# A change to a kernel

A Trainium2 kernel in raw Bass. Each change is traced through the code before it is run; then its result is given, and at the end why.

## The inputs

From the reference program:

~~~python
D_MODEL = 1024
BATCH = 1
SEQ = 256
DEPTH = 1
SB_HEADS = 8
SB_HEAD_DIM = 64
MLA_HEADS = 8
QK_NOPE_DIM = 64
QK_ROPE_DIM = 32
V_HEAD_DIM = 64
Q_LORA_RANK = 256
KV_LORA_RANK = 128
SB_WIDTH = SB_HEADS * SB_HEAD_DIM
MLA_WIDTH = MLA_HEADS * V_HEAD_DIM
D_MIX = SB_WIDTH + MLA_WIDTH
IN_COLS = 3 * SB_WIDTH + Q_LORA_RANK + KV_LORA_RANK + QK_ROPE_DIM
D_FF = 2816
CONV_WIDTH = 3
PLE_DIM = 256
Q_BLOCK = 128
ROPE_THETA = 10000.0
NORM_EPS = 1e-6
MAX_POS_OFFSET = 4096
CHUNK = 64
D_MIX_2 = D_MODEL
C_CONV = D_MIX_2 // 4
CONV_WIDTH_2 = 31
N_HEADS = 8
HEAD_DIM = 64
D_ATT = N_HEADS * HEAD_DIM
D_Q_LAT = 256
D_KV_LAT = 128
IDX_HEADS = 8
IDX_DIM = 64
TOPK_MAX = 256
C_POOL = D_MIX_2 // 4
POOL_WINDOWS = (2, 4, 8, 16)
POOL_GROUP = C_POOL // 4
N_GROUPS = 4
EXPERTS_PER_GROUP = 8
N_EXPERTS = N_GROUPS * EXPERTS_PER_GROUP
D_EXPERT = 512
MOE_BLOCK = 128
EPS = 1e-6
IN_SPLITS = (C_CONV, C_CONV, D_Q_LAT, D_KV_LAT, IDX_HEADS * IDX_DIM, IDX_DIM, IDX_HEADS, C_POOL)
def setup_inputs(seed=0):
    out = dict(first_inputs(seed))
    for name, value in second_inputs(seed + 1).items():
        if name != "x":
            out[name + "_2"] = value
    return out
def setup_inputs(seed=0):
    import zlib
    import numpy as np
    out = dict(_drawn_inputs(seed))
    spreads = {}
    factors = {'conv_b': 6.183,
     'g_ple_gate': 5.526,
     'b_ple_gate': 8.0,
     'norm1_g_2': 8.0,
     'conv_b_2': 52.749,
     'conv_ln_g_2': 8.0,
     'conv_ln_b_2': 50.986,
     'q_norm_g_2': 8.0,
     'kv_norm_g_2': 8.0,
     'w_uq_2': 3.159,
     'w_uk_2': 3.061,
     'pool_scale_2': 5.623,
     'norm2_g_2': 5.33,
     'router_g_b_2': 8.0,
     'router_e_b_2': 8.0}
    for name, (base, spread) in spreads.items():
        noise = np.random.default_rng([zlib.crc32(name.encode()), seed]).standard_normal(out[name].shape)
        drawn = base * np.exp(spread * noise) if base else spread * noise
        out[name] = __import__('jax').numpy.asarray(drawn.astype(out[name].dtype))
    for name, factor in factors.items():
        out[name] = (out[name] * factor).astype(out[name].dtype)
    return out
~~~

## The kernel

This version passes the check below. Parts that the changes do not touch are left out, as marked.

~~~python
import math
import concourse.bass as bass
from concourse import mybir
from contextlib import ExitStack
import numpy as np
F32 = mybir.dt.float32
F32R = mybir.dt.float32r
I32 = mybir.dt.int32
ALU = mybir.AluOpType
ACT = mybir.ActivationFunctionType
# ... lines 11 to 17 stand in the diff
GONE = -3.4e38
OUTSIDE = -3.0e38
COLS = [
    ("g_pre_mix", 8), ("g_q_lat", 2), ("g_kv_lat", 1), ("g_grp", 8), ("g_post_mix", 8), ("g_pre_ffn", 8),
    ("conv_w", 132), ("conv_b", 44), ("g_post_ffn", 8), ("g_ple_gate", 8), ("b_ple_gate", 8), ("g_post_ple", 8),
# ... lines 23 to 30 left out
CONSTS = [("ident", 128), ("ntri", 128), ("ones", 128), ("rcount", 512), ("freq", 1), ("sign", 1), ("rev", 16), ("iota", 32)]
# ... lines 32 to 36 left out
STREAMS = ["win", "wqkv", "wo", "wup", "wdown", "wple", "wgate", "modw", "win2", "wsm2", "wout2", "exps"]
class Queue:
    def __init__(self, sem, serial=False):
        self.sem, self.count, self.items, self.serial = sem, 0, [], serial
    def __call__(self, fn, *waits, inc=1):
        if self.serial and self.count:
            waits += ((self.sem, self.count),)
        waits = tuple(list(w) if isinstance(w, list) else w for w in waits)
        self.items.append((waits, fn, self.sem if inc else None, 1))
        self.count += 1 if inc else 0
        return (self.sem, self.count)
    def dma(self, fn, sem, value, *waits):
        self.items.append((waits, fn, sem, 16))
        return (sem, value)
    def emit(self, eng):
        seen = {}
        def wait(w):
            if w is None:
# ... lines 55 to 59 left out
            sem, v = w
            if v > seen.get(id(sem), 0):
                eng.wait_ge(sem, v)
                seen[id(sem)] = v
        for waits, fn, sem, by in self.items:
            for w in waits:
                wait(w)
            ins = fn(eng)
            if sem is not None:
                ins.then_inc(sem, by)
def build(nc, A, out):
    with ExitStack() as ctx:
        def sb(name, shape, dt=F32):
            return ctx.enter_context(nc.sbuf_tensor(name, shape, dt))
        def sem(name):
            return ctx.enter_context(nc.semaphore(name))
        ring = sb("ring", [128, RING * SLOT])
        xT = sb("xT", [128, 2048])
        with nc.sbuf_tensor("fr_h", [128, 2048], F32R) as fr_h:
            pass
        hT = sb("hT", [128, 2048])
        sq = sb("sq", [128, 2048])
        yT = sb("yT", [128, 2048])
        with nc.sbuf_tensor("fr", [128, 17408], F32R) as fr:
            pass
        ar = sb("ar", [128, 17408])
        cols = sb("cols", [128, NCOLS])
        con = sb("con", [128, NCON])
# ... lines 88 to 94 stand in the diff
        sp = Queue(None)
        s_ring = [sem(f"s_ring{i}") for i in range(RING)]
        s_out = sem("s_out")
        def load(name, dst, src, *waits):
            return sp.dma(lambda e: e.dma_start(dst, src), sem(f"s_{name}"), 16, *waits)
# ... lines 100 to 107 left out
        def bank(b, lo=0, hi=512):
            return ps[:, b, lo:hi]
        uses = [0] * RING
        freed = [None] * RING
        turn = [0]
# ... lines 113 to 121 stand in the diff
                self.i = i
                uses[i] += 1
# ... lines 124 to 129 stand in the diff
                    freed[self.i] = token
        def stream(name, j, n=SLOT, extra=None):
            return Slot(A[name][j][:, 0:n], n, extra)
        read = [None] * 8
        nextb = [0]
# ... lines 135 to 138 left out
        def mm(o, l, r, start, stop, *waits, inc=0):
            return pe(lambda e: e.matmul(o, l, r, start=start, stop=stop, skip_group_check=True), *waits, inc=inc)
        def chain(o, pairs, *waits, first=True):
            n = len(pairs)
            for k, p in enumerate(pairs):
                t = mm(o, p[0], p[1], first and k == 0, k == n - 1, list(waits) if k == 0 else None,
                       p[2] if len(p) > 2 else None, inc=int(k == n - 1))
# ... lines 146 to 148 left out
        def a_fn(o, i, f, *w, **kw):
            return act(lambda e: e.activation(o, i, f, **kw), *w)
        def v_copy(o, i, *w):
            return dve(lambda e: e.tensor_copy(o, i), *w)
        def v_tt(o, a, b, op, *w):
            return dve(lambda e: e.tensor_tensor(o, a, b, op), *w)
        def v_ts(o, a, s1, s2, op0, op1, *w):
            if op1 is None:
# ... lines 157 to 162 left out
        d_cols = load("cols", cols[:, :], A["cols"])
        d_x = [load(f"x{i}", xT[:, 1024 * i:1024 * i + 1024], A["xT"][:, 1024 * i:1024 * i + 1024]) for i in range(2)]
        w_q = stream("win", 0)
        d_con = load("con", con[:, :], A["con"])
        pos_i = ar[:, 15360:15360 + S].bitcast(I32)
        d_pos = load("pos", pos_i, A["pos"])
        ident, ntri, ones = cn("ident"), cn("ntri"), cn("ones")
        eps = misc[:, 0:1]
        t_eps = dve(lambda e: e.memset(misc[:, 0:1], EPS))
        def norm_scale(src, nt, dim, which, *waits, at=0, b=None):
            t = a_fn(sq[:, at:at + nt * S], src, ACT.Square, *waits)
            b = take() if b is None else b
            t = chain(bank(b, 0, S), [(ones, tile(sq, k, at)) for k in range(nt)], t, read[b], d_con)
            r = rb[:, which, :]
            t = a_fn(sd[:, which, :], bank(b, 0, S), ACT.Sqrt, t, t_eps, bias=eps, scale=1.0 / dim)
            read[b] = t
            return r, dve(lambda e: e.reciprocal(r, sd[:, which, :]), t)
        def apply_norm(dst, src, gain, nt, r, t_r, *waits, at=0):
            out_t = []
            for k in range(nt):
                out_t.append(v_stt(tile(dst, k, at), tile(src, k), gain(k), r, ALU.mult, ALU.mult, t_r, d_cols, *waits))
            return out_t
        class Norm:
            def __init__(self, which, b):
                self.which, self.b, self.n, self.t = which, b, 0, None
                a_fn(misc[:, 2:3], eps, ACT.Sqrt, t_eps)
            def square(self, i, src, *waits):
                return a_fn(sq[:, i * 512:(i + 1) * 512], src, ACT.Square, self.t if i == 0 else None, *waits)
            def add(self, i, tok):
                for n in range(2):
                    k = 2 * i + n
                    self.t = mm(bank(self.b, 0, S), ones, tile(sq, k), k == 0, k == 7, tok, read[self.b] if k == 0 else None,
                                d_con, inc=int(n == 1))
            def end(self):
                r, d = rb[:, self.which, :], sd[:, self.which, :]
                read[self.b] = t = a_fn(d, bank(self.b, 0, S), ACT.Sqrt, self.t, t_eps, bias=eps, scale=1.0 / 1024)
                return r, dve(lambda e: e.reciprocal(r, d), t)
        def residual(src_banks, gain, r, t_r, nb, fill=()):
            nx = Norm(1, nb)
            out, sqd = [], []
            for i, b in enumerate(src_banks):
# ... lines 204 to 216 left out
        sA, sB, wT = 3072, 4608, 6144
# ... lines 218 to 228 left out
        def spread_cond(*waits):
            c = ar[:, cond:cond + 256]
            t = pool(lambda e: e.memset(c, 0.0), *waits)
# ... lines 232 to 241 left out
        def tiles_of(w, m, nt=8, ncol=512, width=128, src=None, toks=None, at=0):
            src, toks = (hT, th) if src is None else (src, toks)
# ... lines 244 to 253 left out
        for name, add, dst in (("sin", 0.0, sinT), ("cos", 0.25, cosT)):
# ... lines 255 to 280 left out
        for i, dst in enumerate((sinT, cosT)):
# ... lines 282 to 302 left out
        read[1] = t_rc = v_ts(rcol, ps[:, 1, 0:2], 1.0 / 128, None, ALU.mult, None, t)
# ... lines 304 to 314 left out
        def weighted(i, src, v, t_src, t_vv, obank):
            for par in range(2):
# ... lines 317 to 320 left out
                t = mm(o[:, 128:256], ar[:, v + 512 + 64 * h:v + 512 + 64 * h + 64], src[:, par * 384 + 256:par * 384 + 384],
                       False, True, inc=1)
# ... lines 323 to 330 left out
        def sb_scores(i):
            b = 2 * (i % 2)
            for par in range(2):
# ... lines 334 to 337 left out
                t = mm(ps[:, b + par, 256:384], ar[rows, k0 + 128:k0 + 256], ar[rows, q0 + 128:q0 + S],
                       False, True, inc=1)
# ... lines 340 to 389 left out
        chain(bank(bq, 0, S), tiles_of(w, 0, ncol=448), w.ready, read[bq])
        t1 = chain(bank(bq, S, 512), tiles_of(w, 128, ncol=448))
        chain(bank(bk, 0, S), tiles_of(w, 256, ncol=448), read[bk])
# ... lines 393 to 395 left out
        read[bq] = t1 = v_tt(by(lat[:, 0:512], S), by(bank(bq), S), wide(rx0, 2), ALU.mult, t1, t_rx)
        read[bk] = tk = v_tt(lat[:, 512:768], bank(bk, 0, S), rx0, ALU.mult, t2)
# ... lines 398 to 401 left out
        read[bkr] = tb
# ... lines 403 to 471 left out
        read[OB[1]] = a_copy(oT[:, 512:1024], bank(OB[1]), pv_done[3])
        t_osb.append(read[OB[1]])
        def softmax_heads(score_pair, mask_pair, scale, v, t_vv, bufs, small, fill=None):
# ... lines 475 to 500 left out
            def part2(i):
                b = 2 * (i % 2)
                s = sbuf[i % 2]
                for par in range(2):
                    for n, lo in ((0, 0), (1, 128), (2, 256)):
                        x = s[:, par * 384 + lo:par * 384 + lo + 128]
                        o = ps[:, b + par, n * 128:n * 128 + 128]
                        t = pe(lambda e, x=x, o=o: e.transpose(o, x, ident), ptok[i], read[b], read[b + 1],
                               inc=int(par == 1 and n == 2))
# ... lines 510 to 584 left out
        def split(src, hi, lo, low, *waits):
            t = a_copy(hi, src, *waits)
            return low(lo, src, hi.bitcast(F32), ALU.subtract, t)
        wp_n, wp_free = [0], [None] * 4
        def weight_parts(src, low, *waits):
# ... lines 590 to 593 left out
            return i, h, l, split(src, h, l, low, wp_free[i], tx if i >= 2 else None, *waits)
# ... lines 595 to 651 left out
        for j in range(6):
            nk = 4 if j < 5 else 2
            w = stream("wdown", j, nk * 1024)
            for k in range(nk):
                f = 4 * j + k
                fh, fl = tile(fr, f, FH), tile(fr, f, FL)
                for m in range(8):
                    if m % 4 == 0:
                        i, wh, wl, t_w = weight_parts(w.ap(k * 1024 + 128 * m, 512), p_tt if k == 3 and m else v_tt, w.ready)
# ... lines 661 to 663 left out
                    t = mm(o, wl[:, c], fh, False, f == 21, inc=int(m % 4 == 3 or (f == 21 and m % 2 == 1)))
# ... lines 665 to 676 left out
        th = apply_norm(hT, xT, lambda k: col("g_ple_gate", k), 8, r, t_r)
        pT, eT = 0, 512
        d_p = sp.dma(lambda e: e.dma_start(ar[:, pT:pT + 512], A["pT"]), sem("s_p"), 16, t)
        w = stream("wple", 0, 2048)
        nextb[0] = 0
        t_e = []
        for i in range(4):
            b = take()
            for n in range(2):
                t = chain(bank(b, n * S, n * S + S), [(w.ap(k * 1024 + 256 * i + 128 * n, 128), tile(ar, k, pT)) for k in range(2)],
                          w.ready, d_p, read[b])
# ... lines 688 to 692 left out
        for j in range(2):
            w = stream("wgate", j)
            for i in range(2):
                b = take() % 4
                chain(bank(b, 0, S), tiles_of(w, 256 * i), w.ready, read[b])
                t = chain(bank(b, S, 512), tiles_of(w, 256 * i + 128))
                c = 2 * j + i
                for n in range(2):
                    t1 = a_fn(tile(yT, 2 * c + n), bank(b, n * S, n * S + S), ACT.Sigmoid, t, bias=col("b_ple_gate", 2 * c + n))
                read[b] = t1
                y = yT[:, 512 * c:512 * c + 512]
                t1 = v_tt(y, y, ar[:, eT + 512 * c:eT + 512 * c + 512], ALU.mult, t1, t_e[c])
                tts.append(t1)
                if sqd is not None:
# ... lines 707 to 712 left out
        for i in range(4):
            for n in range(2):
                k = 2 * i + n
                t = v_stt(tile(yT, k), tile(yT, k), col("g_post_ple", k), r, ALU.mult, ALU.mult, t_r, tts)
            o, y = xT[:, i * 512:(i + 1) * 512], yT[:, i * 512:(i + 1) * 512]
            t = p_tt(o, o, y, ALU.add, t)
            t_x.append(t)
# ... lines 720 to 726 stand in the diff
            o = []
            for k in range(8):
                o.append(v_ts(tile(hT, k), tile(hT, k), mod[:, 8 * part_shift + k:8 * part_shift + k + 1], None, ALU.add, None, th[k]))
            return o
# ... lines 731 to 737 stand in the diff
        t_ut = p_tt(ut, ones, ntri, ALU.add, t_x)
        th = modulated(1, 0, "norm1_g", r_x)
        w = stream("win2", 0)
        chain(bank(0, 0, S), tiles_of(w, 0), w.ready, read[0])
# ... lines 742 to 746 left out
        read[1] = tg = a_fn(gate, bank(1), ACT.Sigmoid, t, t_x)
        upad = ar[:, up:up + 572].rearrange("p (c t) -> p c t", t=286)
        read[0] = t_u = v_tt(upad[:, :, 30:286], by(bank(0), S), by(gate, S), ALU.mult, tg, t, t_z)
        acc = [ar[:, cacc + S * c:cacc + S * c + S] for c in range(2)]
        t_c = [v_ts(acc[0], upad[:, 0, 0:S], col("conv_k2", 0), col("conv_b2", 0), ALU.mult, ALU.add, t_u, d_cols)]
        for k in range(1, 31):
            t_c[0] = v_stt(acc[0], upad[:, 0, k:k + S], col("conv_k2", k), acc[0], ALU.mult, ALU.add, t_c[0])
        t_c.append(a_fn(acc[1], upad[:, 1, 0:S], ACT.Identity, t_u, d_cols, scale=col("conv_k2", 31), bias=col("conv_b2", 1)))
        t_cp = {}
        def taps(lo, hi):
            for k in range(lo, hi):
                o = ar[:, wT + S * (k % 6):wT + S * (k % 6) + S]
                t = a_fn(o, upad[:, 1, k:k + S], ACT.Copy, t_cp.get(k - 6), scale=col("conv_k2", 31 + k))
                t_c[1] = t_cp[k] = p_tt(acc[1], acc[1], o, ALU.add, t, t_c[1])
        taps(1, 11)
        w = stream("win2", 1)
        t_qi = []
        for j in range(2):
            b = 2 + j
            chain(bank(b, 0, S), tiles_of(w, 256 * j), w.ready, read[b])
# ... lines 767 to 770 left out
        w.free(t)
        w = stream("win2", 2)
        t = chain(ps[0:72, 4, 0:S], tiles_of(w, 0, width=72), w.ready, read[4])
        ki, wit = ar[:, kiT:kiT + S], ar[64:72, wiT:wiT + S]
# ... lines 775 to 781 stand in the diff
        t_sc = None
        t_relu = {}
        for i in range(4):
            b = 2 * (i % 2)
            for par in range(2):
                rows, m = slice(64 * par, 64 * par + 64), qi + S * i
                mm(ps[:, b + par, 0:128], ar[rows, m:m + 128], ki[rows, 0:128], True, True, t_qi, t_ki, read[b], read[b + 1])
                t = mm(ps[:, b + par, 128:384], ar[rows, m + 128:m + 256], ki[rows, 0:256], True, True, inc=1)
            rl = ar[:, rel + 768 * (i % 2):rel + 768 * (i % 2) + 768]
            t = a_fn(as2(rl), two(b), ACT.Relu, t, t_relu.get(i - 2))
            read[b] = read[b + 1] = t
            taps(25 + i, 26 + i)
            for par in range(2):
                h = 2 * i + par
                tn = []
                for lo, hi, c in ((0, 128, 0), (128, 384, 1)):
                    o = ar[:, score + lo:score + hi]
                    x = rl[:, par * 384 + lo:par * 384 + hi]
                    s_ = wi[:, 8 * c + h:8 * c + h + 1]
                    if h == 0:
                        tn.append(v_ts(o, x, s_, 0.0, ALU.mult, ALU.add, t, t_wi))
                    else:
                        tn.append(v_stt(o, x, s_, o, ALU.mult, ALU.add, t, t_sc))
# ... lines 805 to 807 left out
        def row_scale(b, nt, at, dim, c, *waits):
            for j in range(2):
                for k in range(nt):
                    o = at + k * S + 128 * j
                    t = mm(ps[:, b, j:j + 1], sq[:, o:o + 128], ones[:, 0:1], j == 0 and k == 0, k == nt - 1, *waits,
                           inc=int(j == 1 and k == nt - 1))
            return row_root(b, dim, c, t)
        def row_root(b, dim, c, t):
            m = misc[:, c:c + 4]
            read[b] = t = a_fn(m[:, 0:2], ps[:, b, 0:2], ACT.Sqrt, t, t_eps, bias=eps, scale=1.0 / dim)
            return m[:, 2:4], dve(lambda e: e.reciprocal(m[:, 2:4], m[:, 0:2]), t)
        def over_rows(b, r, *waits):
            for j in range(2):
                t = mm(bank(b, 128 * j, 128 * j + 128), r[:, j:j + 1].broadcast_to([128, 128]), ident, True, True, *waits, inc=j)
# ... lines 822 to 826 left out
        read[4] = t1 = a_copy(yT[:, 0:512], bank(4), t1)
        tq = a_fn(sq[:, 0:512], yT[:, 0:512], ACT.Square, t1)
        read[6] = tk = a_copy(yT[:, 512:768], bank(6, 0, S), t2)
        tk2 = a_fn(sq[:, 512:768], yT[:, 512:768], ACT.Square, tk)
        w_u = stream("win2", 3, 2048)
# ... lines 832 to 839 stand in the diff
        t = over_rows(5, rq, t_rq, read[5])
        t_cq = []
        for k in range(2):
            t_cq.append(v_stt(tile(ar, k, cqn), tile(yT, k), col("q_norm", k), bank(5, 0, S), ALU.mult, ALU.mult, t, t1))
        read[5] = t_cq[-1]
        t = over_rows(0, rk_, t_rk, read[0])
        read[0] = t_ckv = v_stt(ar[:, ckvn:ckvn + S], yT[:, 512:768], col("kv_norm"), bank(0, 0, S), ALU.mult, ALU.mult, t, tk)
        t_mu = chain(bank(1, 0, S), [(ones, tile(ar, k, cacc)) for k in range(2)], t_c, read[1])
        mu = rb[:, 0, :]
        read[1] = t = a_copy(mu, bank(1, 0, S), t_mu, scale=1.0 / 256)
        cvec = ar[:, cacc:cacc + 512]
        t_d = p_tt(by(cvec, S), by(cvec, S), wide(mu, 2), ALU.subtract, t)
        t_dq = a_fn(sq[:, 768:1280], cvec, ACT.Square, t_d)
        UQ, UK, UV, RW = 0, 1024, 2048, 2560
        w = stream("wsm2", 0, 3104)
        t_qu, t_qa = [], []
        for j in range(2):
            b = 4 if j == 0 else 6
            for n in range(2):
                t = chain(bank(b, n * S, n * S + S),
# ... lines 860 to 866 stand in the diff
                h = 2 * i + par
                t = chain(bank(b, par * S, par * S + S), [(w.ap(UK + 128 * h, 128), tile(ar, i, qu), t_qu[i // 2])], read[b])
            read[b] = a_copy(ar[:, qabs + 512 * i:qabs + 512 * i + 512], bank(b), t)
            t_qa.append(read[b])
        t_vd = []
        for j in range(2):
            b = (7, 5)[j]
            t = chain(bank(b), [(ar[:, ckvn + 128 * j:ckvn + 128 * j + 128], w.ap(UV, 512), t_ckv)], read[b])
            read[b] = a_copy(ar[:, vd + 512 * j:vd + 512 * j + 512], bank(b), t)
            t_vd.append(read[b])
        rw, pw = ar[:, rwo:rwo + 288], ar[:, pwo:pwo + 256]
        pool(lambda e: e.tensor_copy(rw, w.mem[:, RW:RW + 288]), w.ready)
        t_rw = pool(lambda e, w=w: e.tensor_copy(pw, w.mem[:, RW + 288:RW + 544]), w.ready)
        w.free([t, t_rw])
        t = over_rows(1, rc, t_rc, read[1])
        read[1] = t_dn = v_tt(by(cvec, S), by(cvec, S), wide(bank(1, 0, S), 2), ALU.mult, t, t_d)
        t_mix = []
        for c in range(2):
            t_mix.append(a_fn(tile(yT, c), acc[c], ACT.Silu, t_dn, t_cq, scale=col("ln_g", c), bias=col("ln_b", c)))
        sc = ar[:, score:score + 384]
        far = ar[0:64, score:score + 384].rearrange("p (c t) -> p c t", t=64)[:, 1:6:4, :]
        t = dve(lambda e: e.memset(far, OUTSIDE), t_sc)
# ... lines 889 to 895 stand in the diff
                tw[c] = dve(lambda e, x=x, m=m: e.max(m, x), tw[c])
            for c, (lo, hi) in enumerate(((0, 128), (128, 384))):
                x, m = wk[:, lo:hi], m8[:, 8 * c:8 * c + 8]
                tw[c] = dve(lambda e, x=x, m=m: e.match_replace(x, m, x, GONE), tw[c])
# ... lines 900 to 903 left out
        t2 = p_tt(pview(p2, 2)[:, :, 16:272], puv[:, :, 16:272], puv[:, :, 15:271], ALU.add, t_pu)
# ... lines 905 to 910 left out
        for lo, src, c in ((0, p2, 0), (64, p4, 0), (0, p8, 1), (64, p16, 1)):
            o = ar[lo:lo + 64, pmx + S * c:pmx + S * c + S]
            s_ = ar[lo:lo + 64, src + 16:src + 272]
            rco = CON["rcount"][0] + S * c
# ... lines 915 to 921 stand in the diff
        rw3 = rw.rearrange("p (k n) -> p k n", n=36)
        t_rwg = p_tt(rwg.rearrange("p (k n) -> p k n", n=36), rw3,
                     gc.rearrange("p (k o) -> p k o", o=1).broadcast_to([128, 8, 36]), ALU.mult, t_rw, t_gc, t_u)
        rbias = ar[:, rbo:rbo + 36]
        def dsa_scores(i, b):
            for par in range(2):
# ... lines 928 to 930 left out
                t = mm(ps[:, b + par, 128:384], ar[:, q + 128:q + 256], ar[:, ckvn:ckvn + 256], True, True, inc=1)
            return t
        def dsa_mask(i, b, s, t, t_free):
            m2 = ma.rearrange("p (o n) -> p o n", o=1).broadcast_to([128, 2, 384])
            t = v_tt(as2(s), two(b), m2, ALU.add, t, t_free, t_ma)
            read[b] = read[b + 1] = t
            return t
        w_2 = [stream("wout2", j) for j in range(2)]
        mixed, started = [None] * 8, set()
        def wout2(i, ks, last=False):
            b = 4 + i
            for n in range(2):
                for k in ks:
                    t = mm(bank(b, n * S, n * S + S), w_2[i // 2].ap(k * 512 + 256 * (i % 2) + 128 * n, 128), tile(yT, k),
                           b not in started, last and k == ks[-1], w_2[i // 2].ready, mixed[k], read[b],
                           inc=int(n == 1 and k == ks[-1]))
                    started.add(b)
            return t
        def dsa_fill(i):
            if i == 0:
                for k in range(8):
                    t = mm(ps[:, 4, 0:36], sh[:, k:k + 1].broadcast_to([128, 128]), rw3[:, k, :], k == 0, k == 7,
                           t_mod, t_rw, read[4], inc=int(k == 7))
                read[4] = v_tt(rbias, ps[:, 4, 0:36], col("router_b", 0, 36), ALU.add, t, d_cols)
                t_rb.append(read[4])
            elif i == 1:
                for c in range(2):
                    t = chain(bank(5, S * c, S * c + S), [(pw[:, 128 * c:128 * c + 128], tile(ar, c, pmx), t_pm)], t_rw, read[5])
                t_arena.append(t)
                for c in range(2):
                    mixed[c] = t_mix[c]
                    mixed[6 + c] = a_fn(tile(yT, 6 + c), bank(5, S * c, S * c + S), ACT.Copy, t, t_dn, scale=col("pool_scale", c))
# ... lines 963 to 967 left out
        t_rb, t_arena = [], []
        OB = (6, 7)
        t_at = []
        for j, t in enumerate(softmax_heads(dsa_scores, dsa_mask, 0.125, vd, t_vd,
                              [[pair(o, i) for i in range(2)] for o in (sA, wT)], small, dsa_fill)):
# ... lines 973 to 979 stand in the diff
            for n in range(2):
                k = 2 * i + n
                for j in range(2):
                    o = k * S + 128 * j
                    mm(ps[:, LG, 36 * j:36 * j + 36], xT[:, o:o + 128], rwg[:, 36 * k:36 * k + 36], k == 0 and j == 0, k == 7,
                       tt[k], t_rwg, read[LG])
                for j in range(2):
                    o = k * S + 128 * j
                    t = mm(ps[:, ST, j:j + 1], sq[:, o:o + 128], ones[:, 0:1], k == 0 and j == 0, k == 7, sqd[i], read[ST],
                           inc=int(n == 1 and j == 1))
            return t
        for i in range(4):
# ... lines 992 to 995 left out
                k = 2 * i + n
                tt.append(v_stt(tile(xT, k), bank(b, n * S, n * S + S), mod[:, 16 + k:17 + k], tile(xT, k), ALU.mult, ALU.add, t, t_mod))
            read[b] = tt[-1]
            sqd.append(a_fn(sq[:, i * 512:(i + 1) * 512], xT[:, i * 512:(i + 1) * 512], ACT.Square, tt[-1], t_rc))
# ... lines 1000 to 1006 stand in the diff
                k = 4 * (n % 2) + c
                x = xT[:, k * S + 128 * (n // 2):k * S + 128 * (n // 2) + 128]
                t = pe(lambda e, b=b, c=c, x=x: e.transpose(ps[:, b, 128 * c:128 * c + 128], x, ident), read[b], tt[k],
                       inc=int(c == 3))
            read[b] = a_fn(yT[:, 512 * n:512 * n + 512], bank(b), ACT.Copy, t, t_rh, t_lg, scale=r_h[:, n // 2:n // 2 + 1])
            t_h2.append(read[b])
        go = 80
        lg = ar[:, 0:72].rearrange("p (j n) -> p j n", n=36)
        def alloc(n):
            nonlocal go
            o = ar[:, go:go + 2 * n].rearrange("p (j n) -> p j n", n=n)
            go += 2 * n
# ... lines 1019 to 1022 left out
        def bc(m, n):
            return m.broadcast_to([128, 2, n])
        def first_max(p, n, t):
            m, t = rmax(p, t)
            k = alloc(n)
            t1 = v_tt(k, p, bc(m, n), ALU.is_equal, t)
            rv = cn("rev")[:, 0:n].rearrange("p (o n) -> p o n", o=1).broadcast_to([128, 2, n])
            t1 = v_tt(k, k, rv, ALU.mult, t1)
            m2, t1 = rmax(k, t1)
            return m, k, v_tt(k, k, bc(m2, n), ALU.is_equal, t1), t
        t = [v_stt(lg[:, j, :], ps[:, LG, 36 * j:36 * j + 36], r_h[:, j:j + 1], rbias, ALU.mult, ALU.add, t_lg, t_rh, t_rb, t_arena)
             for j in range(2)]
        read[LG] = t
        gm, goh, t, t_gm = first_max(lg[:, :, 0:4], 4, t)
        dg = alloc(4)
        t_dg = v_tt(dg, lg[:, :, 0:4], bc(gm, 4), ALU.subtract, t_gm)
        t_dg = a_fn(dg, dg, ACT.Exp, t_dg)
        def four(ap):
            return ap.rearrange("p j (g e) -> p j g e", e=8)
        def over(ap):
            return ap.rearrange("p j (o e) -> p j o e", o=1).broadcast_to([128, 2, 4, 8])
        gex = goh.rearrange("p j (g o) -> p j g o", o=1).broadcast_to([128, 2, 4, 8])
        pick, el = alloc(32), alloc(8)
        t = v_tt(four(pick), four(lg[:, :, 4:36]), gex, ALU.mult, t)
# ... lines 1047 to 1053 left out
        t = v_tt(msk, oh1, oh2, ALU.add, t)
        M = alloc(32)
        tM = v_tt(four(M), gex, over(msk), ALU.mult, t)
        key = alloc(32)
        t_k1 = v_ts(key, M, -1000.0, 1000.0, ALU.mult, ALU.add, tM)
        rk = 1
        m0, m1_ = M[:, 0, :], M[:, 1, :]
# ... lines 1061 to 1085 stand in the diff
        v_tt(oh2, oh2, bc(de, 8), ALU.mult, t2, t_oh2, t)
        gat = alloc(8)
        t2 = v_tt(gat, oh1, oh2, ALU.add, (dve.sem, dve.count))
# ... lines 1089 to 1114 stand in the diff
                for c in range(4):
# ... lines 1116 to 1123 stand in the diff
                    x = ps[:, b, 128 * c:128 * c + 128]
                    if n:
                        t1 = a_fn(o, x, ACT.Identity, t, t_used.get(g - 2), t_gc, scale=gc[:, k:k + 1], bias=sh[:, k:k + 1])
                    else:
# ... lines 1128 to 1137 stand in the diff
                    w = stream("exps", j, extra=more.get(j))
                    for kk_ in range(2):
                        k = 2 * s_ + kk_
                        for q in range(4):
                            t = mm(ps[32 * q:32 * q + 32, hbk, :], sq[:, x0 + 128 * k + 32 * q:x0 + 128 * k + 32 * q + 32],
                                   w.ap(1024 * q + 512 * kk_, 512), k == 0, k == 7, w.ready, t_xg[g], read[hbk],
# ... lines 1144 to 1150 stand in the diff
            if g + 1 < NE // 4:
                gather(g + 1)
            for k in range(4):
                t = pe(lambda e, k=k: e.transpose(ps[:, 0, 128 * k:128 * k + 128], ar[:, av + 128 * k:av + 128 * k + 128], ident),
                       t_av, read[0], inc=int(k == 3))
# ... lines 1156 to 1166 stand in the diff
                               w.ap(1024 * q + 512 * n, 512), k == 0, k == 3, w.ready, t_aT, read[2 + n],
                               inc=int(n == 1 and q == 3))
                w.free(t)
            p_w2 = t
            read[2] = ty0 = a_copy(ar[:, ysb:ysb + 512], bank(2), t, p_cmb)
            read[3] = ty1 = v_copy(ar[:, ysb + 512:ysb + 1024], bank(3), t, p_cmb)
            for m in range(8):
                t = mm(ps[:, YB[m // 2], (m % 2) * S:(m % 2) * S + S], ar[:, ysb + 128 * m:ysb + 128 * m + 128],
                       ar[:, st:st + S], g == 0 and m % 2 == 0, g == NE // 4 - 1, ty0, ty1, t_st, read[YB[m // 2]],
                       inc=int(m == 7))
            p_cmb = t
        def add_experts(t):
            tt = []
            for i, b in enumerate(YB):
# ... lines 1181 to 1187 left out
        main = (pe, act, dve, pool, sp)
        others = [Queue(sem(f"o_{n}")) for n in ("pe", "act", "dve")]
        o_ring = [sem(f"o_ring{i}") for i in range(RING)]
        def overflow(pe, act, dve, sp):
            uses, freed, turn = [0] * RING, [None] * RING, [0]
            def slot(j):
                i = turn[0] % RING
                turn[0] += 1
                uses[i] += 1
                dst = ring[:, i * SLOT:(i + 1) * SLOT]
                return i, sp.dma(lambda e: e.dma_start(dst, A["exps"][j]), o_ring[i], 16 * uses[i], freed[i])
            def omm(o, l, r, start, stop, *waits, inc=0):
                return pe(lambda e: e.matmul(o, l, r, start=start, stop=stop, skip_group_check=True), *waits, inc=inc)
            rd = [None] * 8
            gT, grow, gbc, oa, sl = 1024, 1536, 2048, 2560, 4608
            t = dve(lambda e: e.scalar_tensor_tensor(out=G, in0=key, scalar=32.0, in1=G, op0=ALU.is_ge, op1=ALU.mult))
            for j in range(2):
                t2 = pe(lambda e, j=j: e.transpose(ps[0:32, 0, 128 * j:128 * j + 128], G[:, j, :], ident), t, inc=j)
# ... lines 1206 to 1208 left out
            for n in range(4):
                for c in range(4):
                    y = yT[:, 512 * n + 128 * c:512 * n + 128 * c + 128]
                    t = pe(lambda e, n=n, c=c, y=y: e.transpose(ps[:, n, 128 * c:128 * c + 128], y, ident),
                           rd[0] if n == 0 else None, inc=int(c == 3))
                for c in range(4):
                    k = 4 * (n % 2) + c
                    o, x = hT[:, k * S + 128 * (n // 2):k * S + 128 * (n // 2) + 128], ps[:, n, 128 * c:128 * c + 128]
                    t_gT = rd[n] = act(lambda e, o=o, x=x, k=k: e.activation(o, x, ACT.Identity, scale=gc[:, k:k + 1],
                                                                          bias=sh[:, k:k + 1]), t)
            t_gr, t_gb, t_a2, t_sl = [None] * 2, [None] * 2, [None] * 2, [None] * 2
            for ex in range(NE):
                p, q = ex % 2, ex % 4
                gr = ar[0:32, grow + S * p:grow + S * p + S]
                ic = con[0:32, CON["ident"][0] + ex:CON["ident"][0] + ex + 1]
                t = dve(lambda e, gr=gr, ic=ic: e.tensor_scalar(gr, gTt, ic, None, ALU.mult), t_gT, t_gr[p])
                gb = ar[:, gbc + S * p:gbc + S * p + S]
                t_gr[p] = t = omm(bank(3, 0, S), ones[0:32, :], gr, True, True, t, rd[3], inc=1)
                rd[3] = t_gbc = act(lambda e, gb=gb: e.activation(gb, bank(3, 0, S), ACT.Copy), t, t_gb[p])
                acts = []
                hs = []
                for hbk in range(2):
                    for s_ in range(4):
                        i, rdy = slot(12 * (ex // 4) + 4 * hbk + s_)
                        for m in range(4):
                            for kk_ in range(2):
                                k = 2 * s_ + kk_
                                o = i * SLOT + 1024 * q + 512 * kk_ + 128 * m
                                t = omm(ps[:, m // 2, (m % 2) * S:(m % 2) * S + S] if hbk == 0 else
                                        ps[:, 2 if m < 2 else 3, (m % 2) * S:(m % 2) * S + S],
                                        ring[:, o:o + 128], tile(hT, k), k == 0 and m % 2 == 0, k == 7,
# ... lines 1240 to 1242 left out
                for m in range(4):
# ... lines 1244 to 1248 left out
                    t1 = dve(lambda e, s2=s2, a_=a_, m=m, c=c: e.tensor_tensor(a_, s2, ps[:, 2 + m // 2, c:c + S], ALU.mult), t1, t_a2[p])
# ... lines 1250 to 1267 left out
        ends = [(q.sem, q.count) for q in (pe, act, dve, pool)]
# ... lines 1269 to 1271 left out
        def branch(mine, over):
            def run(e):
# ... lines 1274 to 1276 left out
                with e.If_ne(reg, 0):
                    for s_, n in ends:
                        e.wait_ge(s_, n)
# ... lines 1280 to 1318 left out
def lay_out(I):
# ... lines 1320 to 1326 left out
    A["pos"] = np.ascontiguousarray(np.broadcast_to(L["positions"].astype(np.int32).reshape(1, S), (128, S)))
    def c128(v):
        return v.reshape(-1, 128).T
    parts = {
# ... lines 1331 to 1341 left out
        "router_b": np.broadcast_to(np.concatenate([L["router_g_b_2"], L["router_e_b_2"].reshape(-1)])[None], (128, 36)),
    }
    A["cols"] = np.ascontiguousarray(np.concatenate([parts[n] for n, _ in COLS], 1))
    assert A["cols"].shape == (128, NCOLS)
# ... lines 1346 to 1348 left out
    rc = np.zeros((128, 512), np.float32)
    for c in range(2):
        for half in range(2):
            rc[64 * half:64 * half + 64, S * c:S * c + S] = 1.0 / np.minimum(n, (2, 4, 8, 16)[2 * c + half])
    consts = {
        "ident": np.eye(128), "ntri": -(j[:, None] >= j[None, :]).astype(np.float32), "ones": np.ones((128, 128)),
        "rcount": rc, "freq": inv[j % 16][:, None], "sign": np.where(j % 32 < 16, -1.0, 1.0)[:, None],
        "rev": np.broadcast_to(16.0 - np.arange(16), (128, 16)), "iota": np.broadcast_to(np.arange(32.0), (128, 32)),
# ... lines 1357 to 1365 left out
    qkv = np.zeros((1, 128, SLOT), np.float32)
# ... lines 1367 to 1380 left out
    sm = np.zeros((1, 128, SLOT), np.float32)
# ... lines 1382 to 1386 left out
    for g in range(4):
        lo = 64 * (g % 2)
        sm[0, lo:lo + 64, 2848 + 128 * (g // 2) + lo:2848 + 128 * (g // 2) + lo + 64] = L["pool_w_2"][g]
# ... lines 1390 to 1392 left out
    ex = np.empty((NE // 4, 12, 128, 4, 1024), np.float32)
    for i, nm in enumerate(("exp_w1_2", "exp_w3_2")):
        w = L[nm].reshape(NE // 4, 4, 4, 2, 128, 512)
        ex[:, 4 * i:4 * i + 4] = w.transpose(0, 2, 4, 1, 3, 5).reshape(NE // 4, 4, 128, 4, 1024)
    ex[:, 8:12] = L["exp_w2_2"].reshape(NE // 4, 4, 4, 128, 1024).transpose(0, 2, 3, 1, 4)
    A["exps"] = ex.reshape(3 * NE, 128, SLOT)
    return A
# ... lines 1400 to 1406 stand in the diff
        arrays[f"in_{name}"] = a
        aps[name] = nc.dram_tensor(f"in_{name}", a.shape, mybir.dt.from_np(a.dtype), kind="ExternalInput").ap()
    out = nc.dram_tensor("out_0", (128, 2048), F32, kind="ExternalOutput").ap()
    build(nc, aps, out)
# ... lines 1411 to 1413 left out
~~~

## The check

Each version is built for the chip and then run in the instruction-level simulator with its race detector on. The run must end, and the outputs must be finite and agree with the reference within bounds. A version can fail by a data race, a semaphore race, a deadlock, NaN or inf, wrong values, a read of memory that it has not written, or a refusal by the build. The simulator fills memory that was never written with NaN and refuses most reads of bytes that still belong to an earlier tile.

## Change 1, to the kernel above

~~~diff
--- before.py
+++ after.py
@@ -11,7 +11,7 @@
 AX = mybir.AxisListType
 S = 256
 NE = 32
-RING = 6
+RING = 7
 SLOT = 4096
 EPS = 1e-6
 BIG = 1e30
@@ -88,7 +88,7 @@
         flag = sb("flag", [128, 1], I32)
         rb = sb("rb", [128, 2, S])
         sd = sb("sd", [128, 2, S])
-        misc = sb("misc", [128, 384])
+        misc = sb("misc", [128, 304])
         ps = ctx.enter_context(nc.psum_tensor("ps", [128, 8, 512], F32))
         pe, act, dve = (Queue(sem(f"s_{n}")) for n in ("pe", "act", "dve"))
         pool = Queue(sem("s_pool"), serial=True)
@@ -113,9 +113,14 @@
         class Slot:
             def __init__(self, src, n, extra=None):
                 if extra is not None:
-                    at, name, waits = extra
-                    self.i, self.mem = None, ar[:, at:at + n]
-                    self.ready = load(name, self.mem, src, waits)
+                    name, places, waits = extra
+                    self.i, self.parts, s_, lo = None, [], sem(f"s_{name}"), 0
+                    for c, dst in enumerate(places):
+                        hi = lo + dst.shape[1]
+                        self.ready = sp.dma(lambda e, dst=dst, lo=lo, hi=hi: e.dma_start(dst, src[:, lo:hi]), s_, 16 * c + 16,
+                                            waits)
+                        self.parts.append((lo, hi, dst))
+                        lo = hi
                     return
                 i = turn[0] % RING
                 turn[0] += 1
@@ -124,6 +129,10 @@
                 dst = self.mem = ring[:, i * SLOT:i * SLOT + n]
                 self.ready = sp.dma(lambda e: e.dma_start(dst, src), s_ring[i], 16 * uses[i], freed[i])
             def ap(self, lo, n):
+                if self.i is None:
+                    for a, b, m in self.parts:
+                        if a <= lo and lo + n <= b:
+                            return m[:, lo - a:lo - a + n]
                 return self.mem[:, lo:lo + n]
             def free(self, token):
                 if self.i is not None:
@@ -720,7 +729,7 @@
             nx.add(i, nx.square(i, o, t))
         r_x = nx.end()
         def modulated(part_scale, part_shift, gain, r_x):
-            gc = misc[:, 320:328]
+            gc = misc[:, 64:72]
             t_g = v_stt(gc, mod[:, 8 * part_scale:8 * part_scale + 8], 1.0, col(gain, 0, 8), ALU.add, ALU.mult, t_mod)
             r, t_r = r_x
             th = apply_norm(hT, xT, lambda k: gc[:, k:k + 1], 8, r, t_r, t_g)
@@ -731,7 +740,7 @@
         up, cacc, ctmp, qi, kiT, wiT = 0, 576, 1088, 1600, 2624, 2880
         cqn, ckvn, qu, qabs, vd, score = 3136, 3648, 3904, 4928, 6976, 8000
         rel, work, madd, p2, p4, p8, p16 = 8384, 9920, 10304, 10688, 11232, 11776, 12048
-        pu, pmx, sA, wT, rwo, pwo, rbo, utri = 12320, 12864, 13376, 14912, 16448, 16736, 16992, 17028
+        pu, pmx, sA, wT, rwo, pwo, rbo, utri = 12320, 12864, 13376, 14912, 16448, 16736, 17244, 17280
         t_z = pool(lambda e: e.memset(ar[:, up:up + 576], 0.0), t_x)
         t_z3 = pool(lambda e: e.memset(ar[:, p2:pu + 544], 0.0), t_x)
         ut = ar[:, utri:utri + 128]
@@ -775,7 +784,7 @@
         a_copy(ki[0:64, :], ps[0:64, 4, 0:S], t)
         t_wt = a_copy(wit, ps[64:72, 4, 0:S], t, scale=512 ** -0.5)
         read[4] = t_ki = a_copy(ki[64:128, :], ps[0:64, 4, 0:S], t)
-        wi = misc[:, 336:352]
+        wi = misc[:, 80:96]
         for j in range(2):
             t = mm(ps[:, 5, 8 * j:8 * j + 8], wit[:, 128 * j:128 * j + 128], ident[64:72, 64:72], True, True, t_wt, read[5], inc=j)
         read[5] = t_wi = a_copy(wi, ps[:, 5, 0:16], t)
@@ -832,8 +841,8 @@
         for j in range(2):
             t = chain(bank(7, S * j, S * j + S), tiles_of(w_u, 128 * j, ncol=256), w_u.ready, read[7])
             if j == 0:
-                rq, t_rq = row_scale(5, 2, 0, 256, 372, tq, read[5])
-                rk_, t_rk = row_scale(0, 1, 512, 128, 376, tk2, read[0])
+                rq, t_rq = row_scale(5, 2, 0, 256, 116, tq, read[5])
+                rk_, t_rk = row_scale(0, 1, 512, 128, 120, tk2, read[0])
         w_u.free(t)
         puv = ar[:, pu:pu + 544].rearrange("p (c t) -> p c t", t=272)
         read[7] = t_pu = a_copy(puv[:, :, 16:272], by(bank(7), S), t, t_z3)
@@ -860,7 +869,7 @@
                           [(w.ap(UQ + k * 512 + 256 * j + 128 * n, 128), tile(ar, k, cqn), t_cq[k]) for k in range(2)], w.ready, read[b])
             read[b] = a_copy(ar[:, qu + 512 * j:qu + 512 * j + 512], bank(b), t)
             t_qu.append(read[b])
-        rc, t_rc = row_scale(1, 2, 768, 256, 380, t_dq, read[1])
+        rc, t_rc = row_scale(1, 2, 768, 256, 124, t_dq, read[1])
         for i in range(4):
             b = (7, 5, 4, 6)[i]
             for par in range(2):
@@ -889,7 +898,7 @@
         wk = ar[:, work:work + 384]
         t = v_copy(wk, sc, t)
         tw = [t, t]
-        m8 = misc[:, 352:368]
+        m8 = misc[:, 96:112]
         for rnd in range(8):
             for c, (lo, hi) in enumerate(((0, 128), (128, 384))):
                 x, m = wk[:, lo:hi], m8[:, 8 * c:8 * c + 8]
@@ -915,7 +924,7 @@
             tpm.append(p_tt(o, s_, con[lo:lo + 64, rco:rco + S], ALU.mult, t16, d_con))
         pmv = by(ar[:, pmx:pmx + 512], S)
         t_pm = p_tt(pmv, pmv, puv[:, :, 16:272], ALU.subtract, tpm)
-        gc = misc[:, 304:312]
+        gc = misc[:, 48:56]
         t_gc = v_stt(gc, mod[:, 32:40], 1.0, col("norm2_g", 0, 8), ALU.add, ALU.mult, t_mod)
         sh = mod[:, 24:32]
         rwg = ar[:, ctmp:ctmp + 288]
@@ -973,7 +982,7 @@
             read[OB[j]] = a_copy(yT[:, 512 + 512 * j:1024 + 512 * j], bank(OB[j]), t, t_ckv)
             mixed[2 + 2 * j] = mixed[3 + 2 * j] = read[OB[j]]
             t_at.append(read[OB[j]])
-        t_arena += [t, t_at, t_c, t_pm]
+        t_arena += [t, t_at, t_c, t_pm, t_pu, t_d]
         LG, ST = 0, 1
         tt, t_lg, sqd = [], None, []
         def tile_sums(i):
@@ -1000,7 +1009,7 @@
             if i:
                 t_lg = tile_sums(i - 1)
         t_lg = tile_sums(3)
-        r_h, t_rh = row_root(ST, 1024, 384 - 16, t_lg)
+        r_h, t_rh = row_root(ST, 1024, 112, t_lg)
         t_h2 = []
         for n, b in enumerate((2, 3, 4, 5)):
             for c in range(4):
@@ -1061,25 +1070,27 @@
         chain(ps[:, rk, 0:32], [(ut, m0)], tM, t_ut, read[rk])
         t_rk0 = chain(ps[:, rk, 32:64], [(ones, m0), (ut, m1_)])
         t_rk = chain(ps[:, rk, 64:96], [(ones, m0), (ones, m1_)])
-        S_, SG = 1024, 3072
+        S_, SG = 512, 1024
         key2 = key.rearrange("p j n -> p (j n)")
         t_key = v_tt(key2, key2, ps[:, rk, 0:64], ALU.add, t_k1, t_rk)
         iota = cn("iota").rearrange("p (o c) -> p o c", o=1)
-        sel = ar[:, S_:S_ + 2048].rearrange("p (j n) -> p j n", j=2)
-        selg = ar[:, SG:SG + 2048].rearrange("p (j n) -> p j n", j=2)
-        t_S = {}
-        def choose(lo, hi):
+        t_S, t_SG, t_taken, t_turned = {}, {}, {}, {}
+        def choice(base, g):
+            o = base + 256 * (g % 2)
+            return ar[:, o:o + 256].rearrange("p (j n) -> p j n", j=2)
+        def choose(g):
+            t_S[g] = []
             for j in range(2):
-                o = sel[:, j, 32 * lo:32 * hi].rearrange("p (e c) -> p e c", c=32)
-                kb = key[:, j, lo:hi].rearrange("p (e o) -> p e o", o=1).broadcast_to([128, hi - lo, 32])
-                t_S[lo, j] = v_tt(o, kb, iota.broadcast_to([128, hi - lo, 32]), ALU.is_equal, t_key)
-        choose(0, 4)
+                o = choice(S_, g)[:, j, :].rearrange("p (e c) -> p e c", c=32)
+                kb = key[:, j, 4 * g:4 * g + 4].rearrange("p (e o) -> p e o", o=1).broadcast_to([128, 4, 32])
+                t_S[g].append(v_tt(o, kb, iota.broadcast_to([128, 4, 32]), ALU.is_equal, t_key, t_taken.get(g - 2),
+                                   t_SG.get(g - 2)))
+        choose(0)
         gs = alloc(1)
         t1 = dve(lambda e: e.tensor_reduce(gs[:, :, 0], dg, AX.X, ALU.add), t_dg)
         de = alloc(1)
         t2 = v_tt(de, m2, m1, ALU.subtract, t_m1, t_m2)
         t2 = a_fn(de, de, ACT.Exp, t2)
-        choose(4, 32)
         den = alloc(1)
         t1 = v_stt(den, de, 1.0, gs, ALU.add, ALU.mult, t1, t2)
         t1 = dve(lambda e: e.reciprocal(den, den), t1)
@@ -1089,26 +1100,30 @@
         t2 = v_tt(gat, gat, bc(den, 8), ALU.mult, t1, t2)
         G = alloc(32)
         tG = v_tt(four(G), gex, over(gat), ALU.mult, t2)
-        assert go <= 1024
+        assert go <= 512
         mxc = alloc(1)
         t = dve(lambda e: e.tensor_reduce(mxc[:, 0, :], ps[:, rk, 64:96], AX.X, ALU.max), t_rk)
         read[rk] = t
         t_flag = v_ts(flag[:, :], mxc[:, 0, :], 32.0, None, ALU.is_gt, None, t)
-        t_SG = []
-        for j in range(2):
-            o = selg[:, j, :].rearrange("p (e c) -> p e c", c=32)
-            x = sel[:, j, :].rearrange("p (e c) -> p e c", c=32)
-            gb = G[:, j, :].rearrange("p (e o) -> p e o", o=1).broadcast_to([128, 32, 32])
-            t_SG.append(pool(lambda e, o=o, x=x, gb=gb: e.tensor_tensor(o, x, gb, ALU.mult), tG, t_S[0, j], t_S[4, j]))
+        def weigh(g):
+            t_SG[g] = []
+            for j in range(2):
+                o, x = (choice(base, g)[:, j, :].rearrange("p (e c) -> p e c", c=32) for base in (SG, S_))
+                gb = G[:, j, 4 * g:4 * g + 4].rearrange("p (e o) -> p e o", o=1).broadcast_to([128, 4, 32])
+                t_SG[g].append(pool(lambda e, o=o, x=x, gb=gb: e.tensor_tensor(o, x, gb, ALU.mult), tG, t_S[g],
+                                    t_turned.get(g - 2)))
+        weigh(0)
         YB = (4, 5, 6, 7)
-        more = {4: (7936, "more0", t_arena), 5: (12032, "more1", t_arena)}
-        sl, av, aT, ysb, st = 5120, 5632, 6144, 6656, 7680
+        free_at = [[ar[:, 3840 + SLOT * i:3840 + SLOT * (i + 1)]] for i in range(3)]
+        free_at.append([hT[:, :], ar[:, 16128:17152], rb.rearrange("p a t -> p (a t)"), sd.rearrange("p a t -> p (a t)")])
+        more = {5 + i: (f"more{i}", places, t_arena) for i, places in enumerate(free_at)}
+        av, aT, ysb, st = 1536, 2048, 2560, 3584
+        sl = aT
         W1, W2_ = bank(0), bank(1)
         t_xg, t_used = {}, {}
         t_sl = t_av = t_aT = t_y = t_st = None
         p_aT = p_w2 = p_cmb = None
         def gather(g):
-            lo = 0 if g == 0 else 4
             tk_ = []
             for n in range(2):
                 b = 2 + n
@@ -1116,8 +1131,7 @@
                     k = 4 * n + c
                     t = chain(ps[:, b, 128 * c:128 * c + 128],
                               [(yT[:, 1024 * j + 128 * k:1024 * j + 128 * k + 128],
-                                sel[:, j, 128 * g:128 * g + 128]) for j in range(2)],
-                              t_S[lo, 0], t_S[lo, 1], t_h2, read[b])
+                                choice(S_, g)[:, j, :]) for j in range(2)], t_S[g], t_h2, read[b])
                 for c in range(4):
                     k = 4 * n + c
                     o = sq[:, 1024 * (g % 2) + 128 * k:1024 * (g % 2) + 128 * k + 128]
@@ -1128,10 +1142,13 @@
                         t1 = v_ts(o, x, gc[:, k:k + 1], sh[:, k:k + 1], ALU.mult, ALU.add, t, t_used.get(g - 2), t_gc)
                 read[b] = t1
                 tk_.append(t1)
-            t_xg[g] = tk_
+            t_xg[g], t_taken[g] = tk_, t
         gather(0)
         for g in range(NE // 4):
             x0 = 1024 * (g % 2)
+            if g + 1 < NE // 4:
+                choose(g + 1)
+                weigh(g + 1)
             for hbk in range(2):
                 for s_ in range(4):
                     j = 12 * g + 4 * hbk + s_
@@ -1144,7 +1161,7 @@
                                    inc=int(kk_ == 1 and q == 3))
                     w.free(t)
                 if hbk == 0:
-                    t_sl = a_fn(ar[:, sl:sl + 512], W1, ACT.Silu, t, t_av)
+                    t_sl = a_fn(ar[:, sl:sl + 512], W1, ACT.Silu, t, t_av, p_w2)
                     read[0] = t_sl
             t_used[g] = t
             read[1] = t_av = v_tt(ar[:, av:av + 512], ar[:, sl:sl + 512], W2_, ALU.mult, t, t_sl, p_aT)
@@ -1156,11 +1173,12 @@
             p_aT = t
             read[0] = t_aT = a_copy(ar[:, aT:aT + 512], bank(0), t, p_w2)
             for j in range(2):
-                t = pe(lambda e, j=j, g=g: e.transpose(ps[:, 1, 128 * j:128 * j + 128], selg[:, j, 128 * g:128 * g + 128], ident),
-                       t_SG, read[1], inc=j)
+                t = pe(lambda e, j=j, g=g: e.transpose(ps[:, 1, 128 * j:128 * j + 128], choice(SG, g)[:, j, :], ident),
+                       t_SG[g], read[1], inc=j)
+            t_turned[g] = t
             read[1] = t_st = v_copy(ar[:, st:st + S], bank(1, 0, S), t, p_cmb)
             for k in range(4):
-                w = stream("exps", 12 * g + 8 + k)
+                w = stream("exps", 12 * g + 8 + k, extra=more.get(12 * g + 8 + k))
                 for n in range(2):
                     for q in range(4):
                         t = mm(ps[32 * q:32 * q + 32, 2 + n, :], ar[:, aT + 128 * k + 32 * q:aT + 128 * k + 32 * q + 32],
@@ -1400,7 +1418,7 @@
 def kernel(**inputs):
     import concourse.bacc as _bacc
     from concourse.bass_utils import run_bass_kernel_spmd as _run
-    nc = _bacc.Bacc("TRN2", target_bir_lowering=False, num_devices=1)
+    nc = _bacc.Bacc("TRN2", target_bir_lowering=False, num_devices=1, dynamic_dma_scratch_size=1024)
     arrays, aps = {}, {}
     for name, a in lay_out(inputs).items():
         a = np.ascontiguousarray(a)
~~~

### Trace

1. The hunks, in order.
   - `RING` goes 6→7. `misc` shrinks 384→304 columns.
   - `Slot` can place one load in several pieces on one semaphore, and `ap` looks the piece up.
   - `misc` columns move down by 256: `gc` 48 and 64, `wi` 80, `m8` 96, roots 112 to 127.
   - `rbo` and `utri` move to 17244 and 17280.
   - `t_arena` gains `t_pu, t_d`.
   - Selections become two rotating 256-column buffers at 512 (`S_`) and 1024 (`SG`), filled by `choose(g)` and `weigh(g)`.
   - `av, aT, ysb, st` move to 1536, 2048, 2560, 3584, and `sl = aT`.
   - Four expert loads (j = 5..8) go outside the ring. The w2 stream takes `extra`. The DMA scratch becomes 1024.

2. Space, in bytes per partition.
   - The ring is 7·16384 = 114688. xT, hT, sq and yT add 32768, and `ar` adds 69632, giving 217088.
   - `con` has 946 columns, 3784 bytes. rb and sd add 4096, misc 1216, and flag at most 32, giving 226216.
   - 229376 − 1024 = 228352, so about 2,000 bytes remain for `cols`, or about 490 columns.
   - The visible `COLS` give 243. The names used by the second layer add about 125 more, plus any modulation bias. The full list is left out, but the known part fits.
   - All printed DMAs are on SP, so the Pool descriptor scratch carries no printed traffic.

3. Do the `Slot` pieces cover every read?
   - Places 0 to 2 are single 4096-column pieces: 3840..7936, 7936..12032, 12032..16128.
   - Place 3 has widths 2048, 1024, 512, 512, which sum to 4096.
   - It serves j = 8, that is g=0, k=0 of w2, which reads `w.ap(1024 * q + 512 * n, 512)`. For q=0,1 the read lies in hT. For q=2 it is 2048..3072, in `ar`. For q=3 it is 3072..3584 in rb and 3584..4096 in sd. No read straddles a piece.
   - Increments are 16 each and `ready` is (sem, 64). The Trainium skill's DMA page warns against partial counts with shared semaphores. Here only the full sum of all four is awaited, so that hazard is absent.
   - The key mapping is 5,6,7 (hbk=1, s_=1..3) and 8, each used once. `free` skips them because `i` is None.

4. Arena columns at the top: pwo ends at 16992, place 3 covers 16128..17152, rbo is 17244..17280 and utri is 17280..17408. `ar` ends at 17408. `ut` and `rbias`, which live longer, are outside every expert load.

5. Who still reads the overwritten memory when the loads start?
   - The loads wait for `t_arena`.
   - hT: its last printed reader is the `w_u` chain on PE. `t_pu` waits for it, and later PE tokens cover it too.
   - rb: `mu` is read by the Pool subtraction `t_d`, now in the list. rb[:, 1] was used to make `th`, before the PE reads.
   - sd: the reciprocal read precedes `r`, hence precedes `th`.
   - vd, qabs and ckvn are PE operands of attention, ended by `t_at`.
   - pw is read by the PE chain in `dsa_fill(1)`, whose token is appended.

6. rw at 16448..16736 now lies in place 3; before, no extra load reached past 16128.
   - Readers are the `dsa_fill(0)` matmuls, which precede the appended PE token, and the Pool multiply `t_rwg = p_tt(... rw3 ...)`.
   - `t_pm` is in the list, but it is the Pool instruction before `t_rwg`. The printed wait on `t_rwg` is in `tile_sums`, after `t_arena` is made.
   - An order therefore exists only if some attention step passes through a later Pool instruction. Pool is `serial=True`, so any such instruction would carry `t_rwg` along.
   - The bodies of `softmax_heads` that produce `ptok[i]` are left out. Probabilities are normalised before their transpose, since the output copies use no scale, but the engine is not shown. This stays open as the main risk.

7. Does the smaller allocation area hold?
   - From 80, `first_max` on 4 takes 12 to 92, and dg goes to 100. pick and el go to 180.
   - Two 8-wide searches with one copy between go to about 236. msk goes to 252, M to 316, key to 380.
   - gs, de and den go to 386, gat to 402, G to 466.
   - The assertion of 512 holds with room, and `mxc` ends at 468. The hidden lines are estimated here.

8. The rotation of selections.
   - `choose(0)` writes 512..768, and `gather(0)` reads it.
   - At g=0, `choose(1)` writes 768..1024 with both `.get(-1)` waits empty.
   - At g=1, `choose(2)` rewrites 512 and waits `t_taken[0]` (PE) and `t_SG[0]` (Pool reader).
   - At g=6, `choose(7)` waits those of 5. At g=7 nothing is chosen.
   - `weigh(g+1)` waits `t_turned[g-1]`, set by that iteration's transposes, and `t_S[g+1]`. The transposes wait `t_SG[g]`.
   - Every awaited token is queued earlier, so no cycle forms.
   - The old rwg at 1088..1376 lies under SG. `weigh(0)` waits `tG`, which descends from `t_lg`, after the last rwg matmul.

9. `sl = aT` aliasing.
   - SiLU at trip g writes 2048..2560 and waits `t_av` of trip g−1 and the added `p_w2`, the previous w2 matmuls.
   - DVE then reads it for `av`. The transposes wait `t_av`, and `t_aT` waits those transposes before it overwrites. At g=0 both prior tokens are None, and the older arena readers precede the router chain.

10. Column moves in `misc`.
    - The printed windows 48..56, 64..72, 80..96, 96..112, 112..116, 116..128 are disjoint.
    - Whether `small` or `mod` overlaps them is set in left-out lines. A uniform shift of 256 with the size ending at 304 is consistent with a 48-column `mod` at 256..304, but that is not shown.

11. Overflow: it writes hT and low arena columns only after waiting for `ends` of the four engines. The PE end covers reads of place 3. Its own `o_ring` has RING entries, so seven slots match.

12. Weighing. Slots, pieces, rotation and aliasing all close. The riskiest new access is the place 3 DMA over rw against the Pool read in `t_rwg`. No printed line closes it directly. It closes only if the attention steps behind `t_at` use Pool, and otherwise it is a race. hT and rb are closed by `t_arena += [..., t_pu, t_d]`. The forecast leans slightly to a pass, with a data race as the main alternative.

Verdict before the run: it passes the check (chance of passing: 56 in 100).

### Result

The version failed with a data race.

~~~text
RaceCondition: Single-core race (core 0)
READ(ring) without proper synchronization with prior op WRITE(ring) that updates s_ring4 to 112, but this READ only waited on s_ring4 >= 96. The prior op is SDMA packets on HWDGE queue of SP (qSPDynamicHW) engines 0,1,2,3,4,5,6,7,8,9,10,11,12,13,14,15 (#52 on engine 0).
Prior Instruction I-142 :  SP DMACopy wait:S[s_pe]>=288 out=[dt.float32@ring_set+16384:[[28672, 128], [1, 4096]]] in=[dt.float32@in_exps_set:[[4096, 128], [1, 4096]]] queue=qSPDynamicHW mode=Copy oob_is_err=True cce_op=AluOpType.bypass single_packet=False ant_dge_precooked=True  update:S[s_ring4]+=16
Current Instruction I-12374 :  PL TensorCopy wait:S[s_pool]>=120 out=[dt.float32@ar_set+16448:[[17408, 128], [1, 288]]] in=[dt.float32@ring_set+18944:[[28672, 128], [1, 288]]]  update:S[s_pool]++1
~~~

## Trying a fix

The read at ring+18944 is slot 4 (16384) plus RW = 2560, so it is the Pool copy into rw at 16448. Its lambda looks up w at emission, when w is the last expert stream, while w.ready was taken from wsm2. From wsm2, two wout2 loads and the ring's expert loads follow. Before, 94 ring expert loads put the last 96 places on, the same slot modulo 6. With RING = 7 and four loads outside, it is 94 places on, three slots further modulo 7. That is the slot of expert load 0, which raises s_ring4 to 112. The copy must bind w when queued, as its neighbour does; an added wait would still copy wrong data. No other printed lambda uses a rebound w. Step 6's open read of rw gets its token, t_rwg, in t_arena too.

~~~diff
--- before.py
+++ after.py
@@ -885,5 +885,5 @@
             t_vd.append(read[b])
         rw, pw = ar[:, rwo:rwo + 288], ar[:, pwo:pwo + 256]
-        pool(lambda e: e.tensor_copy(rw, w.mem[:, RW:RW + 288]), w.ready)
+        pool(lambda e, w=w: e.tensor_copy(rw, w.mem[:, RW:RW + 288]), w.ready)
         t_rw = pool(lambda e, w=w: e.tensor_copy(pw, w.mem[:, RW + 288:RW + 544]), w.ready)
         w.free([t, t_rw])
@@ -983,5 +983,5 @@
             mixed[2 + 2 * j] = mixed[3 + 2 * j] = read[OB[j]]
             t_at.append(read[OB[j]])
-        t_arena += [t, t_at, t_c, t_pm, t_pu, t_d]
+        t_arena += [t, t_at, t_c, t_pm, t_pu, t_d, t_rwg]
         LG, ST = 0, 1
         tt, t_lg, sqd = [], None, []
~~~

The copy now reads wsm2's own slot, matching w.ready and the token given to w.free, so both the race and the wrong router weights go. The wait on t_rwg orders the Pool read of rw before the place 3 load; t_rwg needs only earlier work, so no cycle is likely. No count or space changes. Remaining risks are left-out readers of hT, rb or sd, and left-out lambdas that bind late. A pass is the likelier outcome. Chance of passing: 84 in 100.

The patched version passed the check.

The run confirms that binding `w` in the copy into `rw` cures the fault; the patched version was not run on a chip. The added `t_rwg` is not proven, since no run tested it alone. It may order more than needed: all four loads outside the ring and the `lg` instructions wait on `t_arena`, though only place 3 covers `rw`. A wait on the place 3 load alone would be narrower.

## Why change 1 failed

The deciding rule is Python's late binding of closures, seen in the code: a lambda's free name is looked up when `emit` runs `ins = fn(eng)`, while `w.ready` is evaluated when its line runs. Before the change, only the coincidence that 96 is a multiple of 6 protected the copy. A chip would be harmed too: whatever the timing, `rw` would hold something other than the router weights (not run).

The trace in hindsight. No step visited `pool(lambda e: e.tensor_copy(rw, w.mem[:, RW:RW + 288]), w.ready)`. Step 11 let the ring size pass on the number of semaphores alone, and step 6 examined the readers of `rw` but never the copy that fills it. The neighbour's `w=w`, together with `self.items.append((waits, fn, ...))`, was the printed hint. Step 12's claim that the slots all close is therefore false: with seven slots, `w.mem` at emission no longer names the slot of `wsm2`. Counting turns from `wsm2` to the last `stream("exps", ...)` under both ring sizes would have exposed the lost coincidence.

Step 12's main risk, place 3 landing on `rw` before `t_rwg` has read it, is not what the message names, and no run confirms or refutes it. The patched version orders that read before the load by adding `t_rwg` to `t_arena`; the `dsa_fill(0)` matmuls were already ordered by the later PE tokens in the list.

To carry over. When a change alters a ring's size or how many loads pass through it, check every deferred lambda for names that it does not bind and that later lines rebind. Bind each such name where the lambda is made; to see what an unbound one reads, count which slot its final value names.
